# A change to a kernel

A Trainium2 kernel in raw Bass. Each change is traced through the code before it is run; then its result is given, and at the end why.

## The inputs

From the reference program:

~~~python
D_MODEL = 2048
BATCH = 1
SEQ = 256
DEPTH = 2
N_MIXERS = 2
HEAD_DIM = 64
N_HEADS = D_MODEL // HEAD_DIM
SWA_KV_HEADS = 8
SWA_GROUP = N_HEADS // SWA_KV_HEADS
WINDOW = 128
BLOCK = 128
ROPE_THETA = 500000.0
ROT_DIM = HEAD_DIM // 4
D_FF = int(math.ceil((8 * D_MODEL / 3) / 256) * 256)
N_SWA = (DEPTH + 1) // 2
N_FOX = DEPTH // 2
RMS_EPS = 1e-6
kernel_name = "hybrid_swa_sink_fox_swiglu_sandwich"
_drawn_inputs = setup_inputs
def setup_inputs(seed: int = 0) -> dict:
    key = jax.random.key(seed)
    ks = jax.random.split(key, 10)
    f32 = jnp.float32
    x = jax.random.normal(ks[0], (BATCH, SEQ, D_MODEL), f32)
    positions = jnp.broadcast_to(jnp.arange(SEQ, dtype=jnp.int32), (BATCH, SEQ)).astype(jnp.int32)
    norm_gains = 1.0 + 0.05 * jax.random.normal(ks[1], (DEPTH, 4, D_MODEL), f32)
    swa_in_dim = (N_HEADS + 2 * SWA_KV_HEADS) * HEAD_DIM
    swa_w_in = jax.random.normal(ks[2], (N_SWA, D_MODEL, swa_in_dim), f32) * D_MODEL ** -0.5
    swa_sinks = 0.5 * jax.random.normal(ks[3], (N_SWA, N_HEADS), f32)
    swa_w_out = jax.random.normal(ks[4], (N_SWA, N_HEADS * HEAD_DIM, D_MODEL), f32) * (N_HEADS * HEAD_DIM) ** -0.5
    fox_in_dim = 3 * N_HEADS * HEAD_DIM + N_HEADS
    fox_w_in = jax.random.normal(ks[5], (N_FOX, D_MODEL, fox_in_dim), f32) * D_MODEL ** -0.5
    fox_b_f = 2.0 + 0.5 * jax.random.normal(ks[6], (N_FOX, N_HEADS), f32)
    fox_w_out = jax.random.normal(ks[7], (N_FOX, N_HEADS * HEAD_DIM, D_MODEL), f32) * (N_HEADS * HEAD_DIM) ** -0.5
    ffn_w_gate_up = jax.random.normal(ks[8], (DEPTH, D_MODEL, 2 * D_FF), f32) * D_MODEL ** -0.5
    ffn_w_down = jax.random.normal(ks[9], (DEPTH, D_FF, D_MODEL), f32) * D_FF ** -0.5
    return {"x": x, "positions": positions, "norm_gains": norm_gains,
            "swa_w_in": swa_w_in, "swa_sinks": swa_sinks, "swa_w_out": swa_w_out,
            "fox_w_in": fox_w_in, "fox_b_f": fox_b_f, "fox_w_out": fox_w_out,
            "ffn_w_gate_up": ffn_w_gate_up, "ffn_w_down": ffn_w_down}
def setup_inputs(seed=0):
    import zlib
    import numpy as np
    out = dict(_drawn_inputs(seed))
    spreads = {}
    factors = {}
    for name, (base, spread) in spreads.items():
        noise = np.random.default_rng([zlib.crc32(name.encode()), seed]).standard_normal(out[name].shape)
        drawn = base * np.exp(spread * noise) if base else spread * noise
        out[name] = __import__('jax').numpy.asarray(drawn.astype(out[name].dtype))
    for name, factor in factors.items():
        out[name] = (out[name] * factor).astype(out[name].dtype)
    return out
~~~

## The kernel

This version passes the check below. Parts that the changes do not touch are left out, as marked.

~~~python
from contextlib import ExitStack
import concourse.bass as bass
import numpy as np
from concourse import mybir
from concourse.alu_op_type import AluOpType as ALU
F32 = mybir.dt.float32
F32R = mybir.dt.float32r
I32 = mybir.dt.int32
ACT = mybir.ActivationFunctionType
AX = mybir.AxisListType
P = 128
D = 2048
SEQ = 256
NT = SEQ // P
KT = D // P
CH = 512
NC_D = D // CH
DH = 64
NH = D // DH
GH = CH // DH
NG = NH // GH
# ... lines 22 to 25 left out
HALF = ROT // 2
# ... lines 27 to 32 left out
UT = 16
STEPS = NT * UT
RING = 24
STAGE = 8
# ... lines 37 to 43 left out
U_SWA_OUT = U_SWA + SWA_UNITS
U_FFN = [U_SWA_OUT + NC_D, 0]
U_FOX = U_FFN[0] + 3 * FG
U_FOX_OUT = U_FOX + FOX_UNITS
U_FFN[1] = U_FOX_OUT + NC_D
U_END = U_FFN[1] + 3 * FG
# ... lines 50 to 74 stand in the diff
X0_REST_STEPS = {1: (24, 26, 28, 30), 2: (27, 29, 31, 32), 3: (24, 26, 28, 30)}
Y_GAIN_STEPS = {2: (23, 28, 30), 4: (23, 27)}
X_STEPS = {1: (8, 11, 14, 18), 2: (11, 13, 15, 19), 3: (8, 11, 14, 18)}
X_REST_STEPS = {1: (10, 13, 16, 20), 2: (8, 12, 15, 20), 3: (10, 13, 16, 20)}
FG_STEPS = dict(split=34, gate=42, copy=44, turn=46, z=48, exp=50, log=52, cumulate=56, read=57)
HIDDEN_TURNED = {(1, 17): (0, 0), (1, 19): (0, 1), (2, 1): (1, 0), (2, 3): (1, 1)}
HIDDEN_HI = {(1, 25): 0, (2, 5): 1}
HIDDEN_LO = {(1, 23): 0, (2, 5): 1}
HIDDEN_LO_LAST = {(1, 23): 0, (2, 9): 1}
# ... lines 84 to 101 stand in the diff
    return s // UT, s % UT
def transposes_in_order():
# ... lines 104 to 116 left out
def build(nc, x, positions, norm_gains, swa_w_in, swa_sinks, swa_w_out,
          fox_w_in, fox_b_f, fox_w_out, ffn_w_gate_up, ffn_w_down, out):
    with ExitStack() as ctx:
        def sb(name, shape, dt=F32):
            return ctx.enter_context(nc.sbuf_tensor(name, shape, dt))
        def sem(name):
            return ctx.enter_context(nc.semaphore(name))
# ... lines 124 to 129 left out
        ident = sb("ident", [P, P])
# ... lines 131 to 153 left out
        KB = 1024
# ... lines 155 to 157 left out
        def at(name, offset, shape, dt=F32):
            return nc.alloc_sbuf_tensor_at(name, shape, dt, offset=base + offset)
        o_t = at("o_t", 0, [P, KT, SEQ])
        stg = at("stg", 16 * KB, [P, NT, CH])
        v_sb = at("v_sb", 20 * KB, [P, NT, CH])
# ... lines 163 to 174 stand in the diff
        h_lo = at("h_lo", 4 * KB, [P, 4, SEQ], F32R)
        h_sb = at("h_sb", 8 * KB, [P, NT, CH])
        h_t = at("h_t", 12 * KB, [P, 4, SEQ])
        diag = at("diag", 40 * KB, [P, P])
        ssq_end = at("ssq_end", 41 * KB, [P, NC_D + 1])
# ... lines 180 to 189 left out
        bank = [ctx.enter_context(nc.psum_tensor(f"bank{b}", [P, CH], F32)) for b in range(8)]
        main = bank[0:4]
        o_ps, tr_ps = bank[2], bank[3]
        gate_ps = bank[4:6]
        pt_ps = bank[6]
        xt_ps = bank[6:8]
        x_ps = [bank[b] for b in (6, 7, 4, 5)]
        x_loaded = [sem(f"x_loaded{n}") for n in range(NT * NC_D)]
        gains_loaded, pos_loaded, sinks_loaded, bf_loaded, sinks_turned = (
            sem(n) for n in ("gains_loaded", "pos_loaded", "sinks_loaded", "bf_loaded", "sinks_turned"))
        consts_made, gains_tr, gains_made, trig_step, rope_made = (sem(n) for n in ("consts_made", "gains_tr", "gains_made", "trig_step", "rope_made"))
        ident_made, rope_part = sem("ident_made"), sem("rope_part")
        raw_loaded = [sem(f"raw_loaded{k}") for k in range(NSTAGE)]
        hi_ready, lo_ready, tile_used = sem("hi_ready"), sem("lo_ready"), sem("tile_used")
# ... lines 204 to 210 stand in the diff
        gate_done, gate_read, up_done, hidden = sem("gate_done"), sem("gate_read"), sem("up_done"), sem("hidden")
        ht_done, ht_last, ht_hi, ht_lo = sem("ht_done"), sem("ht_last"), sem("ht_hi"), sem("ht_lo")
        down_done, y_added, y_squared = sem("down_done"), sem("y_added"), sem("y_squared")
        gb_loaded, post_sum, post_mean, post_rstd = sem("gb_loaded"), sem("post_sum"), sem("post_mean"), sem("post_rstd")
        y_gained, x_new = sem("y_gained"), sem("x_new")
        x_sum = sem("x_sum")
        x_squared, pre_mean, pre_rstd = sem("x_squared"), sem("pre_mean"), sem("pre_rstd")
        xt_done, xt_hi, xt_lo = sem("xt_done"), sem("xt_hi"), sem("xt_lo")
        fg_loaded, fg_hi_made, fg_lo_made, fg_done = sem("fg_loaded"), sem("fg_hi_made"), sem("fg_lo_made"), sem("fg_done")
        zt_read, z_done, z_summed = sem("zt_read"), sem("z_done"), sem("z_summed")
        fz_dve, fz_act, tri_made, cum_done, cum_made, cum_stored = (sem(n) for n in ("fz_dve", "fz_act", "tri_made", "cum_done", "cum_made", "cum_stored"))
        cum_loaded = [sem(f"cum_loaded{k}") for k in range(4)]
        fg_scaled = sem("fg_scaled")
        biased, stored = sem("biased"), sem("stored")
        p_turned, p_stored, pv_pair = sem("p_turned"), sem("p_stored"), sem("pv_pair")
        p_loaded = [sem(f"p_loaded{k}") for k in range(2)]
        first_turned = sem("first_turned")
        first_stored, first_loaded = ([sem(f"first_{name}{k}") for k in range(2)] for name in ("stored", "loaded"))
        diag_made, pe_summed, pe_read, pe_stored = sem("diag_made"), sem("pe_summed"), sem("pe_read"), sem("pe_stored")
        cum_dram = nc.dram_tensor("cum_scratch", (NH, SEQ), F32, kind="Internal").ap()
        p_dram = [nc.dram_tensor(f"p_scratch{m}", (P, 6 * P), F32, kind="Internal").ap() for m in range(HP)]
        first_dram = [nc.dram_tensor(f"first_scratch{m}", (P, 6 * P), F32, kind="Internal").ap() for m in range(HP)]
        def weights(u, i, pr):
# ... lines 234 to 240 stand in the diff
                c = u - U_SWA
                return cols(swa_w_in[0], D + CH * c if c < 2 else CH * (c - 2))
            if u < U_FFN[0]:
                G, half = divmod(kp, 2)
                w = swa_w_out[0][CH * G:CH * (G + 1), bass.ds(CH * n_out, CH)]
                return [w[row:row + PAIR * DH].rearrange("(m d) n -> d m n", d=DH)
                        for row in (PAIR * DH * half, CH // 2 + PAIR * DH * half)]
            if u < U_FOX or u >= U_FFN[1]:
                layer = 0 if u < U_FOX else 1
                g, part = divmod(u - U_FFN[layer], 3)
# ... lines 251 to 256 left out
            if u < U_FOX_OUT:
                c, part = divmod(u - U_FOX, 3)
# ... lines 259 to 275 left out
        def wait_stg_turned(eng, u, i, t):
            if u <= U_FOX:
                if u > 0:
                    eng.wait_ge(tr_done, TR[("qk", 5 if u == U_FOX else 0 if u == 2 else u - 1, t)] + 1)
                return
            c, part = divmod(u - U_FOX, 3)
# ... lines 282 to 307 left out
        def ffn_part(u):
            for layer in range(2):
                if U_FFN[layer] <= u < U_FFN[layer] + 3 * FG:
                    return (layer, *divmod(u - U_FFN[layer], 3))
            return None
# ... lines 313 to 318 left out
        def groups(u, s):
            for v, at_step in ((u - 2, s + 2 * STEPS), (u - 1, s + STEPS), (u, s)):
                G = attended(v)
                if G is not None:
                    tables = (STD, LAST) if G < NG else (FOX, FOX_LAST)
                    yield G, tables[(G + 1) % NG == 0], at_step
        def score_bank(G, h):
            m, a = divmod(h, 2)
            if G == NG - 1 and m >= 2:
                return bank[(5, 7)[a]]
            return bank[((3, 5), (4, 7))[m % 2][a]]
# ... lines 330 to 336 stand in the diff
            first = t * (P + 1)
            return slice(first, first + (t + 1) * P + sink)
        def outputs_read(G, half):
            return 2 * (G - G // NG) + half
        def head_outputs(kp, t):
            if kp // 2 == NG - 1:
                return o_ps[:, :].rearrange("p (k m) -> p k m", k=2)[:, :, tok(t)]
# ... lines 344 to 355 stand in the diff
            if u <= 1:
                return [(0, t) for t in range(NT) if (u, s) == (1, 14 + 6 * t)]
            found = []
            if u < U_FOX and holds_qk(u) and s == (24 if attended(u) is None else QK_ATTENDED):
                found.append((u, 0))
            if s == 4 and (holds_qk(u - 1) and not is_v(u) or u >= U_FOX and is_v(u)):
                found.append((u - 1, 1))
            return found
# ... lines 364 to 368 left out
        def out_chunk(u):
            if U_SWA_OUT <= u < U_FFN[0]:
                return u - U_SWA_OUT
            if U_FOX_OUT <= u < U_FFN[1]:
                return u - U_FOX_OUT
            return None
# ... lines 375 to 380 left out
        def wait_transposed(eng, layer, g, i, t):
            if turned_on_pe(g, t):
                eng.wait_ge(ht_last, layer + 1)
            else:
# ... lines 385 to 392 stand in the diff
                eng.wait_ge(proj_done, mixer_unit(u) + 1 + LOOP_UNITS * i)
            elif ffn[2] < 2:
                eng.wait_ge((gate_done, up_done)[ffn[2]], ffn[0] * FG + ffn[1] + 1 + i)
            else:
                eng.wait_ge(down_done, NC_D * (ffn[0] * FG + ffn[1]) + n + 1 + NC_D * i)
        def x_part(b, t, q):
            k = NT * q + t if b == 0 else NC_D * t + q
            return NT * NC_D * b + k, x_ps[k % NC_D]
# ... lines 401 to 414 stand in the diff
        def _(sp):
            def load_x(t, q):
                sp.dma_start(x_sb[:, t, col(q)], x[0, tok(t), col(q)]).then_inc(x_loaded[2 * q + t], 16)
            def store_probabilities(G, m):
                sp.wait_ge(first_turned, HP * G + m + 1)
                if G > 0:
                    sp.wait_ge(first_loaded[m % 2], 64 * (2 * (G - 1) + m // 2 + 1))
                sp.dma_start(first_dram[m], first_blocks[m % 2][:, :, :].rearrange("p b r -> p (b r)")).then_inc(first_stored[m % 2], 16)
            def load_probabilities(G, m):
                sp.wait_ge(first_stored[m % 2], 16 * (2 * G + m // 2 + 1))
                if G > 0 or m > 1:
                    sp.wait_ge(pv_done, 2 * G + m // 2)
                blocks = first_dram[m].rearrange("(a j) (b r) -> b j a r", a=P // Q, b=P // Q)
                for b in range(P // Q):
# ... lines 429 to 440 stand in the diff
                        load_x(pr % 2, pr // 2)
                    pair = u * (UT // PAIR) + pr
# ... lines 443 to 457 left out
            for t in range(NT):
                for q in range(NC_D):
                    if (t, q) == (1, ON_PE):
                        continue
                    if (t, q) == (1, NC_D - 1):
                        for h in range(2):
                            sp.wait_ge(x_new, 8 * 3 + 4 * t + q + h)
                            sp.dma_start(out[0, tok(t), half(h)], x_sb[:, t, half(h)]).then_inc(stored, 16)
                        continue
                    sp.wait_ge(x_new, 8 * 3 + 4 * t + q + (0 if t and q > ON_PE else 1))
                    sp.dma_start(out[0, tok(t), col(q)], x_sb[:, t, col(q)]).then_inc(stored, 16)
            sp.wait_ge(stored, 16 * NT * NC_D)
            sp.wait_ge(pe_stored, 16)
        @block.scalar
        def _(act):
# ... lines 473 to 498 left out
            def read_projection(u, i, t):
                wait_swept(act, u, i, t)
                n = out_chunk(u)
                if n is not None:
                    ps = out_bank(u, t)
                    nc.scalar.activation(y_sb[:, t, col(n)], ps[:, :], ACT.Identity)
                    nc.scalar.activation(ps[:, :], ps[:, :], ACT.Square,
                                         accum_out=ssq[:, t, n:n + 1]).then_inc(proj_read, 1)
                    return
                act.wait_ge(pre_rstd, (0 if u < U_FOX else 4) + t + 1)
                if is_v(u):
                    if u >= U_FOX + 3:
                        act.wait_ge(pv_done, 2 * (NG + (u - U_FOX) // 3) + 2 * i)
                    dst = v_sb[:, t, :]
                else:
                    wait_stg_turned(act, u, i, t)
                    dst = stg[:, t, :]
                src = out_bank(u, t)[:, :]
                if 0 < u < U_FOX and not is_v(u):
                    dst = dst.rearrange("p (h a d) -> p a h d", a=2, d=DH)
                    src = src.rearrange("p (a h d) -> p a h d", a=2, d=DH)
                nc.scalar.activation(dst, src, ACT.Identity, scale=pre_r[:, t:t + 1]).then_inc(proj_read, 1)
            def read_queries(u, t):
                act.wait_ge(tr_done, TR[("qk", u, t)] + 1)
                nc.scalar.activation(q_t[:, :, tok(t)], turn_bank(u, t)[:, :].rearrange("p (k m) -> p k m", k=GH // 2),
                                     ACT.Identity).then_inc(tr_read, 1)
            def exponentials(G, i, j):
# ... lines 526 to 528 left out
                if sink:
                    act.wait_ge(sink_set, HP * G + j // 2 + 1)
                b = j % 4
                for t in range(NT):
                    cols = columns(t, sink)
# ... lines 534 to 542 stand in the diff
                nc.scalar.activation(o_t[:, bass.ds(first, 2), :], o_ps[:, :].rearrange("p (k m) -> p k m", k=2),
                                     ACT.Identity).then_inc(o_read, 1)
            def o_heads(layer, kp, t):
                G, g4 = divmod(kp, 2)
                if G == NG - 1:
                    act.wait_ge(pv_done, 2 * (NG * layer + G) + g4 + 1)
# ... lines 549 to 551 left out
                if t == 1:
                    act.wait_ge(tile_used, UT * last + 2 * kp + 2)
                else:
                    wait_swept(act, last, 0, t)
                nc.scalar.activation(a_hi[:, 2 * kp:2 * kp + 2, tok(t)], head_outputs(kp, t), ACT.Identity).then_inc(ot_hi[t], 1)
            def forget_gate(s):
                if s == FG_STEPS["split"]:
                    act.wait_ge(fg_scaled, 1)
                    nc.scalar.activation(fg_hi, fg_raw[:, :, :], ACT.Identity).then_inc(fg_hi_made, 1)
                if s == FG_STEPS["exp"]:
                    act.wait_ge(fz_dve, 2)
                    nc.scalar.activation(fz[:, 2], fz[:, 1], ACT.Exp).then_inc(fz_act, 1)
                    act.wait_ge(fz_act, 1)
                    nc.scalar.activation(fz[:, 3], fz[:, 2], ACT.Ln, bias=1.0).then_inc(fz_act, 1)
# ... lines 566 to 572 stand in the diff
                    if u + 1 in (U_SWA_OUT, U_FOX_OUT) and s in EARLY_O:
# ... lines 574 to 587 stand in the diff
                        if u < U_FOX:
                            for v, t in qk_copied(u, s):
# ... lines 590 to 597 stand in the diff
                            read_output(G, i, when["out"][at_step])
                    if ffn:
                        layer, g, part = ffn
                        f = layer * FG + g
                        if part == 1 and s in (0, 2):
# ... lines 603 to 609 left out
                        if (part, s) in HIDDEN_HI:
                            t = HIDDEN_HI[part, s]
                            wait_transposed(act, layer, g, i, t)
                            nc.scalar.activation(h_hi[:, :, tok(t)], hidden_transposed(g, t), ACT.Identity).then_inc(ht_hi, 1)
# ... lines 614 to 631 left out
            def squares_of_y(b, t, n):
# ... lines 633 to 635 left out
                nc.scalar.activation(main[n][:, :], y_sb[:, t, col(n)], ACT.Square, accum_out=to).then_inc(y_squared, 1)
# ... lines 637 to 660 left out
        def _(dve):
            def rest_tile(u, i, j):
# ... lines 663 to 665 left out
                src, hi, lo = stage[:, n % STAGE, :], ring_hi[:, n % RING, :].bitcast(F32), ring_lo[:, n % RING, :]
# ... lines 667 to 671 left out
            def x_rests(b, t, q):
                n, ps = x_part(b, t, q)
                dve.wait_ge(xt_hi, n + 1)
                hi = a_hi[:, 4 * q:4 * q + 4, tok(t)].bitcast(F32)
# ... lines 676 to 694 left out
            def y_gain(b, t, q):
                dve.wait_ge(gb_loaded, 16 * b)
                if b % 2:
                    dve.wait_ge(proj_read, 2 * mixer_unit((U_FFN[0] if b == 1 else U_FFN[1]) - NC_D + q) + t + 1)
                else:
                    dve.wait_ge(y_squared, 8 * (b // 2 - 1) + 4 * t + q + (2 if (b, t, q) == (4, 1, 3) else 1))
                nc.vector.tensor_tensor(y_sb[:, t, col(q)], y_sb[:, t, col(q)], g_b[:, col(q)], ALU.mult).then_inc(y_gained, 1)
# ... lines 702 to 707 left out
            def read_transposed(u, i, t):
# ... lines 709 to 711 left out
                nc.vector.tensor_copy(dst[:, :, tok(t)], turn_bank(u, t)[:, :].rearrange("p (k m) -> p k m", k=GH // 2)).then_inc(tr_read, 1)
            def turn_keys(u, i, a):
                if a == 0:
                    dve.wait_ge(proj_read, 2 * mixer_unit(u) + 2 + 6 * i)
# ... lines 716 to 721 left out
            def turn_queries(u, i, half):
                if half == 0:
                    dve.wait_ge(proj_read, 2 * mixer_unit(u) + 1 + 6 * i)
# ... lines 725 to 730 left out
            def turn_probabilities(G, i, m):
                dve.wait_ge(normed, GH * G + 2 * m + 2 + GH * i)
                if G < NG:
                    blocks, turned = first_blocks[m % 2], first_turned
                    if 2 * G + m // 2 > 0:
                        dve.wait_ge(first_stored[m % 2], 16 * (2 * G + m // 2))
                else:
                    blocks, turned = p_blocks, p_turned
                    n = HP * (G - NG) + m
                    if n > 0:
                        dve.wait_ge(p_stored, 16 * n + 16 * HP * i)
                pair = prob[:, 2 * m % 4:2 * m % 4 + 2, :]
                nc.vector.transpose(blocks[:, :, 0:2 * Q].rearrange("p b (h i) -> p h b i", i=Q),
                                    pair[:, :, columns(0)].rearrange("p h (b j) -> p h b j", j=Q))
                nc.vector.transpose(blocks[:, :, 2 * Q:6 * Q].rearrange("p b (h t i) -> p h t b i", t=2, i=Q),
                                    pair[:, :, columns(1)].rearrange("p h (t b j) -> p h t b j", t=2, j=Q)).then_inc(turned, 1)
            def masked_max(G, i, j):
                n = GH * G + j
                m, a = divmod(j, 2)
# ... lines 750 to 758 stand in the diff
                else:
                    dve.wait_ge(biased, n - GH * NG + 1 + GH * i)
# ... lines 761 to 768 left out
                last.then_inc(row_maxed, 1)
                dve.wait_ge(row_maxed, n + 1 + GH * i)
                nc.vector.tensor_scalar(neg_mx[:, j, :], row_mx[:, j, :], -1.0, None, ALU.mult).then_inc(maxed, 1)
            def normalise(G, i, m):
# ... lines 773 to 775 left out
                dve.wait_ge(den_inverted, HP * G + m + 1 + HP * i)
                for a in range(2):
# ... lines 778 to 781 left out
                    last.then_inc(normed, 1)
# ... lines 783 to 820 left out
                nc.vector.tensor_scalar(cum_t[:, :], gate_ps[0][0:NH, 0:SEQ], -1.0 / SCALE, None, ALU.mult).then_inc(cum_made, 1)
            def unit(u, i):
# ... lines 823 to 832 stand in the diff
                            y_gain(b, 0, (s - 7) // 4)
                        if s == 17:
                            y_mean(b, 0)
                            y_gain(b, 0, NC_D - 1)
# ... lines 837 to 855 left out
                    if ffn is None:
                        for v, t in qk_copied(u, s):
                            if v == 0 or v >= U_FOX:
# ... lines 859 to 865 stand in the diff
                            part = (u - U_FOX) % 3
                            if part == 1 and s in KEYS_TURNED:
                                turn_keys(u - 1, i, KEYS_TURNED.index(s))
                            if part == 1 and s in QUERIES_TURNED:
                                turn_queries(u, i, QUERIES_TURNED.index(s))
                        if U_FOX <= u <= U_FOX + 1:
                            forget_gate(s + STEPS * (u - U_FOX))
                        if s + STEPS * (u - U_FOX) == FG_STEPS["read"]:
                            read_cumulated()
                    for G, when, at_step in groups(u, s):
                        for j in when["maxima"].get(at_step, ()):
# ... lines 877 to 884 stand in the diff
                        if (part, s) in ((1, 17), (2, 1)):
                            t = 0 if part == 1 else 1
                            dve.wait_ge(gate_read, 2 * f + t + 1 + 2 * i)
                            wait_swept(dve, u if part == 1 else u - 1, i, t)
                            nc.vector.scalar_tensor_tensor(out=h_sb[:, t, :], in0=main[2 + t][:, :], scalar=pre_r[:, t:t + 1],
# ... lines 890 to 914 left out
            def add_y(u, f, i, g, k):
# ... lines 916 to 918 left out
                if u == U_END - 1 and k == 2 * NC_D - 1:
                    dve.wait_ge(y_added, 8 * (f - 1) + k + 1)
                    for h in range(2):
                        dst = y_sb[:, t, half(h)]
                        nc.vector.tensor_tensor(dst, main[n][:, h * CH // 2:(h + 1) * CH // 2], dst, ALU.add).then_inc(y_added, 1)
# ... lines 924 to 970 left out
            for h in range(2):
                part = slice(h * HALF, (h + 1) * HALF)
# ... lines 973 to 994 left out
        def _(pool):
# ... lines 996 to 1048 left out
            def store_probabilities(c, m):
                pool.wait_ge(p_turned, HP * c + m + 1)
                pool.dma_start(p_dram[m], p_blocks[:, :, :].rearrange("p b r -> p (b r)")).then_inc(p_stored, 16)
            def load_probabilities(c, m):
                pool.wait_ge(p_stored, 16 * (HP * c + m + 1))
                if m < 2:
                    pool.wait_ge(pv_done, 2 * (NG + c))
                elif m == 2:
                    pool.wait_ge(pv_pair, 2 * c + 1)
                else:
                    pool.wait_ge(pv_done, 2 * (NG + c) + 1)
                blocks = p_dram[m].rearrange("(a j) (b r) -> b j a r", a=P // Q, b=P // Q)
                for b in range(P // Q):
                    pool.dma_start(p_f[Q * b:Q * (b + 1), m % 2, :, :, :].rearrange("p a n i -> p a (n i)"), blocks[b]).then_inc(p_loaded[m % 2], 16)
# ... lines 1063 to 1070 stand in the diff
                pb = prob[:, j % 4, :]
                later = pb[:, columns(1)]
                nc.gpsimd.tensor_tensor(pb[:, columns(0)], cb[:, 0:P], mask[:, 0, :], ALU.add)
                nc.gpsimd.tensor_copy(later[:, 0:P], cb[:, 0:P])
                nc.gpsimd.tensor_tensor(later[:, P:SEQ], cb[:, P:SEQ], mask[:, 2, :], ALU.add).then_inc(biased, 1)
                if n + 4 < GH * NG:
                    pool.wait_ge(biased, n + 1)
                    load_cum((n + 4) // GH, (n + 4) % GH)
# ... lines 1079 to 1094 left out
            for layer in range(2):
                pool.wait_ge(pv_done, 2 * NG * (layer + 1))
                load_gains(2 * layer + 1)
                for b in (2 * layer + 1, 2 * layer + 2):
                    post(b, 0)
                    if b == 2:
                        pool.wait_ge(tile_used, UT * U_FOX)
# ... lines 1102 to 1109 left out
                if layer == 0:
# ... lines 1111 to 1118 left out
                    for j in range(4):
                        load_cum(0, j)
# ... lines 1121 to 1130 stand in the diff
                        load_probabilities(c, 0)
                        store_probabilities(c, 1)
                        bias(c, 6)
                        bias(c, 7)
# ... lines 1135 to 1139 left out
        def _(pe):
# ... lines 1141 to 1155 left out
            def free_tr(n, i):
                if n >= 1:
                    pe.wait_ge(tr_read, n + TR_LOOP * i)
            def transpose_qk(u, i, t):
                if u < U_FOX:
                    pe.wait_ge(roped, 2 * max(u - 1, 0) + t + 1)
                else:
# ... lines 1163 to 1170 stand in the diff
                last.then_inc(tr_done, 1)
            def scores(G, i, m):
                n = GH * G + 2 * m
                if m == 0:
                    pe.wait_ge(tr_read, TR[("qk", qk_unit(G), 1)] + 1 + TR_LOOP * i)
# ... lines 1176 to 1178 left out
                if maxed_before:
                    pe.wait_ge(row_maxed, maxed_before + GH * i)
                b = G if G < NG else m
                for lo, hi, keys in ((0, P, P), (P, SEQ, SEQ)):
                    for a in range(2):
                        rows = slice(DH * a, DH * (a + 1))
# ... lines 1185 to 1199 stand in the diff
                    pe.wait_ge(proj_read, 2 * mixer_unit(qk_unit(G) + 1) + 2 + 6 * i)
                if m == 2 and (G + 1) % NG == 0:
                    for t in range(NT):
# ... lines 1203 to 1228 stand in the diff
            def hidden_transposes(f, t):
                pe.wait_ge(hidden, 2 * f + t + 1)
                for k in range(4):
                    last = nc.tensor.transpose(xt_ps[t][:, k * P:(k + 1) * P], h_sb[:, t, k * P:(k + 1) * P], ident[:, :])
# ... lines 1233 to 1253 left out
                nc.tensor.matmul(dst[0:NH, P:SEQ], fz[:, 4, 1, :], tri[:, :], start=False, stop=True).then_inc(cum_done, 1)
            def input_block(u, t, j):
# ... lines 1256 to 1262 stand in the diff
                if ffn is None:
                    m = mixer_unit(u)
                    if j == 0:
                        if u == U_FOX:
                            pe.wait_ge(y_added, 8 * (FG - 1) + 4 + t + 1)
                            pe.wait_ge(y_squared, 4 + t + 1)
# ... lines 1269 to 1275 stand in the diff
                            pe.wait_ge(proj_read, 2 * (m - 1) + t + 1 + 6 * i)
                    return out_bank(u, t)
                layer, g, part = ffn
                f = layer * FG + g
                if part < 2:
                    n = 2 * part + t
                    if j == 0:
                        if g > 0:
                            pe.wait_ge(y_added, 8 * (f - 1) + 4 + n + 1 + 8 * i)
                        elif part == 0:
                            pe.wait_ge(proj_read, 2 * mixer_unit(U_FFN[layer] - 1) + t + 1)
# ... lines 1287 to 1296 left out
            def unit(u, i):
                ffn = ffn_part(u)
                down = ffn is not None and ffn[2] == 2
                for s in range(STEPS):
# ... lines 1301 to 1307 stand in the diff
                        n = first * UT + OUT_TILES.index((c, j))
                    if t == 0:
# ... lines 1310 to 1318 left out
                    if t == 1:
                        last.then_inc(tile_used, 1)
# ... lines 1321 to 1326 left out
                    for G, when, at_step in reversed(list(groups(u, s))):
                        for m in when["scores"].get(at_step, ()):
                            scores(G, i, m)
# ... lines 1330 to 1337 stand in the diff
                        if s + STEPS * (u - U_FOX) == FG_STEPS["gate"]:
                            forget_gate()
                        if s + STEPS * (u - U_FOX) == FG_STEPS["turn"]:
# ... lines 1341 to 1360 left out
            nc.tensor.transpose(tr_ps[:, 0:P], gains_in[:, :], ident[:, :]).then_inc(gains_tr, 1)
# ... lines 1362 to 1379 left out
~~~

## The check

Each version is built for the chip and then run in the instruction-level simulator with its race detector on. The run must end, and the outputs must be finite and agree with the reference within bounds. A version can fail by a data race, a semaphore race, a deadlock, NaN or inf, wrong values, a read of memory that it has not written, or a refusal by the build. The simulator fills memory that was never written with NaN and refuses most reads of bytes that still belong to an earlier tile.

## Change 1, to the kernel above

~~~diff
--- before.py
+++ after.py
@@ -50,25 +50,21 @@
 STD = dict(scores={6: (0, 1), 22: (2, 3)},
            maxima={6: (0, 1), 8: (2, 3), 22: (4, 5), 24: (6, 7)},
            exps={7: 0, 8: 1, 10: 2, 11: 3, 23: 4, 24: 5, 26: 6, 27: 7},
-           scaled={9: 0, 13: 1, 25: 2, 29: 3}, turned={},
+           scaled={9: 0, 13: 1, 25: 2, 29: 3},
+           stored={12: 0, 16: 1, 28: 2, 32: 3}, loaded={20: 0, 24: 1, 40: 2, 44: 3},
            pv={42: (0, 1), 60: (2, 3)}, out={43: 0, 61: 1})
 LAST = dict(scores={6: (0, 1), 24: (2,), 31: (3,)},
             maxima={6: (0, 1), 8: (2, 3), 24: (4, 5), 31: (6, 7)},
             exps={7: 0, 8: 1, 10: 2, 11: 3, 25: 4, 26: 5, 32: 6, 33: 7},
             scaled={10: 0, 14: 1, 28: 2, 35: 3},
-            turned={15: 0, 17: 1, 19: 2, 21: 3, 33: 4, 35: 5, 38: 6, 40: 7},
-            pv={32: (0, 1), 43: (2, 3)}, out={})
+            stored={12: 0, 16: 1, 28: 2, 36: 3}, loaded={20: 0, 24: 1, 40: 2, 48: 3},
+            pv={42: (0, 1), 60: (2, 3)}, out={})
 FOX = dict(scores={14: (0, 1), 34: (2, 3)},
            maxima={14: (0, 1), 20: (2, 3), 34: (4, 5), 40: (6, 7)},
            exps={15: 0, 16: 1, 21: 2, 22: 3, 35: 4, 36: 5, 41: 6, 42: 7},
-           scaled={19: 0, 25: 1, 39: 2, 45: 3}, turned={},
+           scaled={19: 0, 25: 1, 39: 2, 45: 3},
            pv={49: (0,), 60: (1,), 69: (2,), 80: (3,)}, out={61: 0, 81: 1})
-FOX_LAST = dict(scores={14: (0, 1), 34: (2, 3)},
-                maxima={14: (0, 1), 16: (2, 3), 34: (4, 5), 36: (6, 7)},
-                exps={15: 0, 16: 1, 18: 2, 19: 3, 35: 4, 36: 5, 38: 6, 39: 7},
-                scaled={17: 0, 21: 1, 37: 2, 41: 3},
-                turned={22: 0, 24: 1, 26: 2, 28: 3, 46: 4, 48: 5, 50: 6, 52: 7},
-                pv={43: (0, 1), 60: (2, 3)}, out={})
+FOX_LAST = dict(FOX, out={})
 QK_ATTENDED = 22
 HP = GH // 2
 X0_STEPS = {1: (22, 24, 26, 28), 2: (25, 27, 29, 31), 3: (22, 24, 26, 28)}
@@ -84,18 +80,20 @@
 Q = 32
 KEYS_TURNED = (1, 4, 7, 13)
 QUERIES_TURNED = (18, 22)
-P_STORED = {12: 0, 16: 1, 28: 2, 32: 3}
-P_LOADED = {20: 0, 24: 1, 40: 2, 44: 3}
 EARLY_O = {20: (0, 0), 22: (1, 0), 24: (2, 0), 28: (0, 1), 30: (1, 1)}
-LATE_O = {0: [(2, 1)], 3: [(3, 0), (3, 1)], 14: [(4, 0), (4, 1)], 30: [(5, 0), (5, 1)],
-          34: [(6, 0), (6, 1)], 44: [(7, 0), (7, 1)]}
+LATE_O = {0: [(2, 1)], 3: [(3, 0), (3, 1)], 14: [(4, 0), (4, 1)], 31: [(5, 0), (5, 1)],
+          44: [(6, 0), (6, 1)], 62: [(7, 0), (7, 1)]}
 LATE_O_FOX = {0: [(2, 1)], 4: [(3, 0), (3, 1)], 8: [(4, 0), (4, 1)], 10: [(5, 0), (5, 1)],
-              14: [(6, 0), (6, 1)], 34: [(7, 0), (7, 1)]}
+              30: [(6, 0), (6, 1)], 50: [(7, 0), (7, 1)]}
 OUT_PHASES = ((0, 0, 0, 6), (0, 1, 0, 6), (0, 0, 6, 8), (0, 1, 6, 8), (1, 0, 0, 8), (1, 1, 0, 8),
-              (0, 0, 8, 10), (0, 1, 8, 10), (1, 0, 8, 10), (1, 1, 8, 10), (0, 0, 10, 12), (0, 1, 10, 12), (1, 0, 10, 12), (1, 1, 10, 12),
-              (0, 0, 12, 16), (0, 1, 12, 16), (1, 0, 12, 16), (1, 1, 12, 16))
+              (0, 0, 8, 10), (0, 1, 8, 10), (1, 0, 8, 10), (1, 1, 8, 10), (2, 0, 0, 10), (2, 1, 0, 10),
+              (0, 0, 10, 12), (0, 1, 10, 12), (1, 0, 10, 12), (1, 1, 10, 12), (2, 0, 10, 12), (2, 1, 10, 12),
+              (0, 0, 12, 16), (0, 1, 12, 16), (1, 0, 12, 16), (1, 1, 12, 16), (2, 0, 12, 16), (2, 1, 12, 16))
 OUT_STEPS = [(c, t, j) for c, t, first, end in OUT_PHASES for j in range(first, end)]
 OUT_TILES = [(c, j) for c, t, j in OUT_STEPS if t == 0]
+INTERLEAVED = 3
+OUT_READ = {77: (0, 0), 81: (0, 1), 85: (1, 0), 89: (1, 1), 93: (2, 0), 97: (2, 1)}
+OUT_GAIN = {84: (0, 0), 88: (1, 0), 92: (0, 1), 98: (1, 1), 102: (0, 2), 106: (1, 2)}
 def step_order(s, first=False):
     if first:
         return s // 4 % 2, s // 8 * 4 + s % 4
@@ -163,12 +161,10 @@
         k_t = at("k_t", 24 * KB, [P, GH // 2, SEQ])
         q_t = at("q_t", 28 * KB, [P, GH // 2, SEQ])
         prob = at("prob", 32 * KB, [P, 4, 3 * P + NT])
-        prob_t = at("prob_t", 38 * KB + 256, [P, 4, 3 * P])
         cum_b = at("cum_b", 44 * KB + 256, [P, 4, SEQ])
         p_f = at("p_f", 38 * KB + 256, [P, 2, P // Q, 6, Q])
         p_blocks = at("p_blocks", 12 * KB, [P, P // Q, 6 * Q])
-        first_prob_t = at("first_prob_t", 44 * KB + 768, [P, 4, 3 * P])
-        first_blocks = [at("first_blocks0", 13 * KB, [P, P // Q, 6 * Q]), at("first_blocks1", 10 * KB, [P, P // Q, 6 * Q])]
+        first_blocks = [at("first_blocks0", 44 * KB + 768, [P, P // Q, 6 * Q]), at("first_blocks1", 47 * KB + 768, [P, P // Q, 6 * Q])]
         y_sb = at("y_sb", 16 * KB, [P, NT, D])
         g_b = at("g_b", 32 * KB, [P, D])
         h_hi = at("h_hi", 0, [P, 4, SEQ], F32R)
@@ -204,7 +200,7 @@
         proj_done, proj_read, roped = sem("proj_done"), sem("proj_read"), sem("roped")
         tr_done, tr_read, qk_turned = sem("tr_done"), sem("tr_read"), sem("qk_turned")
         scored, row_maxed, maxed, exped = sem("scored"), sem("row_maxed"), sem("maxed"), sem("exped")
-        pt_done, pt_read, pv_done = sem("pt_done"), sem("pt_read"), sem("pv_done")
+        pv_done = sem("pv_done")
         sink_set, den_inverted, normed, o_read = (sem(n) for n in ("sink_set", "den_inverted", "normed", "o_read"))
         ot_hi = [sem(f"ot_hi{t}") for t in range(NT)]
         ot_lo = [sem(f"ot_lo{t}") for t in range(NT)]
@@ -234,7 +230,7 @@
             def cols(w, first, row=0):
                 return w[row + pr * PAIR * P:row + (pr + 1) * PAIR * P, bass.ds(first, CH)].rearrange("(k p) n -> p k n", p=P)
             n_out, kp = out_chunk(u), pr
-            if n_out is not None and n_out < 2:
+            if n_out is not None and n_out < INTERLEAVED:
                 n_out, j = OUT_TILES[UT * n_out + PAIR * pr]
                 kp = j // PAIR
             if u < U_SWA_OUT:
@@ -330,7 +326,7 @@
         def out_bank(u, t):
             if u == 1:
                 return main[2 + t]
-            return bank[3 + t] if out_chunk(u) == 1 else main[t]
+            return {1: bank[3 + t], 2: bank[6 + t]}.get(out_chunk(u), main[t])
         def turn_bank(u, t):
             return bank[4] if (u, t) == (0, 1) else pt_ps
         def columns(t, sink=False):
@@ -344,12 +340,6 @@
             return o_t[:, 2 * kp:2 * kp + 2, tok(t)]
         def head_slot(G, m, a):
             return 2 * m + a
-        def turned_by_dma(G):
-            return (G + 1) % NG != 0
-        def p_number(G, j):
-            return GH * (G // NG) + j
-        def turned_columns(G):
-            return first_prob_t if G < NG else prob_t
         def holds_qk(u):
             return u in (0, 2, 3, 4, 5)
         def qk_transposed(u, s):
@@ -385,8 +375,9 @@
                 eng.wait_ge(ht_done, 2 * (layer * FG + g) - layer + t + 1 + 2 * i)
         def wait_swept(eng, u, i, t, n=0):
             ffn = ffn_part(u)
-            if t == 1 and out_chunk(u) == 0:
-                eng.wait_ge(tile_used, UT * u + 28)
+            n_out = out_chunk(u)
+            if t == 1 and n_out is not None and n_out < INTERLEAVED:
+                eng.wait_ge(tile_used, UT * (u - n_out) + 40 + 4 * n_out)
             elif t == 1:
                 eng.wait_ge(tile_used, UT * u + (4 * (n + 1) if ffn and ffn[2] == 2 else UT) + LT * i)
             elif ffn is None:
@@ -401,14 +392,6 @@
         def y_gain_count(b, t, q):
             k = NT * q + t if b % 2 else NC_D * t + q
             return 8 * (b - 1) + k + 1
-        pt_before, qk_before = {}, {}
-        for u in range(U_FFN[1]):
-            for s in range(STEPS):
-                for G, when, at_step in groups(u, s):
-                    if at_step in when["turned"]:
-                        qk_before[G, when["turned"][at_step]] = len(pt_before)
-                for v, t in qk_transposed(u, s):
-                    pt_before[v, t] = len(qk_before)
         ENDS = {U_FFN[0] - 1: 1, U_FOX - 1: 2, U_FFN[1] - 1: 3, U_END - 1: 4}
         block = ctx.enter_context(nc.Block())
         @block.sync
@@ -429,12 +412,12 @@
                     sp.dma_start(p_f[Q * b:Q * (b + 1), m % 2, :, :, :].rearrange("p a n i -> p a (n i)"), blocks[b]).then_inc(first_loaded[m % 2], 16)
             def carry_probabilities(u, pr):
                 v, s = (u - 1, 4 * pr - 12) if pr > 2 else (u - 2, 4 * pr + 20)
-                for G in range(NG - 1):
-                    at_step = STEPS * (v - 3 - G) + s
-                    if at_step in P_STORED:
-                        store_probabilities(G, P_STORED[at_step])
-                    if at_step in P_LOADED:
-                        load_probabilities(G, P_LOADED[at_step])
+                for G in range(NG):
+                    when, at_step = (STD, LAST)[G == NG - 1], STEPS * (v - 3 - G) + s
+                    if at_step in when["stored"]:
+                        store_probabilities(G, when["stored"][at_step])
+                    if at_step in when["loaded"]:
+                        load_probabilities(G, when["loaded"][at_step])
             def unit(u, i):
                 for pr in range(UT // PAIR):
                     if u == 0 and pr != 1:
@@ -534,9 +517,6 @@
                     last = nc.scalar.activation(prob[:, b, cols], prob[:, b, cols], ACT.Exp, bias=neg_mx[:, j, t:t + 1],
                                                 accum_out=den[:, j, t:t + 1])
                 last.then_inc(exped, 1)
-            def read_probabilities(G, i, j):
-                act.wait_ge(pt_done, p_number(G, j) + 1)
-                nc.scalar.activation(turned_columns(G)[:, j % 4, :], pt_ps[:, 0:3 * P], ACT.Identity).then_inc(pt_read, 1)
             def read_output(G, i, g4):
                 act.wait_ge(pv_done, 2 * G + g4 + 1 + 2 * i)
                 first = 4 * (G % NG) + 2 * g4 + 4 * i
@@ -566,7 +546,7 @@
             def unit(u, i):
                 ffn = ffn_part(u)
                 for s in range(STEPS):
-                    if s == 0 and u > 1 and ffn_part(u - 1) is None and out_chunk(u - 1) != 0:
+                    if s == 0 and u > 1 and ffn_part(u - 1) is None and out_chunk(u - 1) not in range(INTERLEAVED):
                         read_projection(u - 1, i, 1)
                     if u == 0 and s in (4, 10):
                         read_projection(0, i, s // 10)
@@ -574,14 +554,15 @@
                         o_heads(0 if u < U_FOX else 1, *EARLY_O[s])
                     if ffn is None:
                         n = out_chunk(u)
-                        if n in (0, 1):
+                        if n is not None:
                             for kp, t in (LATE_O if u < U_FOX else LATE_O_FOX).get(STEPS * n + s, ()):
                                 o_heads(0 if u < U_FOX else 1, kp, t)
-                            if n == 1 and s in (20, 24):
-                                read_projection(u - 1, i, (s - 20) // 4)
-                            if n == 1 and s == 28:
-                                read_projection(u, i, 0)
-                        elif u > 0 and s == (30 if u == 1 else 16):
+                            if STEPS * n + s in OUT_READ:
+                                c, t = OUT_READ[STEPS * n + s]
+                                read_projection(u - n + c, i, t)
+                        if n == INTERLEAVED and s == 16:
+                            read_projection(u, i, 0)
+                        elif n is None and u > 0 and s == (30 if u == 1 else 16):
                             read_projection(u, i, 0)
                         if U_FOX <= u <= U_FOX + 1:
                             forget_gate(s + STEPS * (u - U_FOX))
@@ -590,8 +571,6 @@
                                 if v > 0:
                                     read_queries(v, t)
                     for G, when, at_step in groups(u, s):
-                        if at_step in when["turned"]:
-                            read_probabilities(G, i, when["turned"][at_step])
                         if at_step in when["exps"]:
                             exponentials(G, i, when["exps"][at_step])
                         if at_step in when["out"]:
@@ -750,9 +729,7 @@
                 dve.wait_ge(scored, n + 1 + GH * i)
                 b = j % 4
                 if G < NG:
-                    if n >= GH * (NG - 1) + 4:
-                        dve.wait_ge(pt_done, p_number(G, j - 4) + 1)
-                    elif n >= 4:
+                    if n >= 4:
                         dve.wait_ge(first_turned, (n - 4) // 2 + 1)
                     init = sinks[:, GH * G + 4 * a + m:GH * G + 4 * a + m + 1]
                     add = mask[:, :, :].rearrange("p a b -> p (a b)")
@@ -823,10 +800,8 @@
                 ffn = ffn_part(u)
                 for s in range(STEPS):
                     n = out_chunk(u)
-                    if n == 2 and s in (2, 4):
-                        y_gain(1 if u < U_FOX else 3, (s - 2) // 2, 0)
-                    if n in (2, 3) and s in (6, 10):
-                        y_gain(1 if u < U_FOX else 3, (s - 6) // 4, n - 1)
+                    if n is not None and STEPS * n + s in OUT_GAIN:
+                        y_gain(1 if u < U_FOX else 3, *OUT_GAIN[STEPS * n + s])
                     if u in ENDS:
                         b = ENDS[u]
                         if b % 2 == 0 and s in (7, 11, 15):
@@ -859,7 +834,7 @@
                                 read_transposed(v, i, t)
                         if u + 1 in (U_SWA_OUT, U_FOX_OUT) and s in EARLY_O:
                             o_rests(0 if u < U_FOX else 1, *EARLY_O[s])
-                        if n in (0, 1):
+                        if n is not None:
                             for kp, t in (LATE_O if u < U_FOX else LATE_O_FOX).get(STEPS * n + s, ()):
                                 o_rests(0 if u < U_FOX else 1, kp, t)
                         if U_FOX <= u < U_FOX_OUT:
@@ -877,8 +852,7 @@
                             masked_max(G, i, j)
                         if at_step in when["scaled"]:
                             normalise(G, i, when["scaled"][at_step])
-                            if turned_by_dma(G):
-                                turn_probabilities(G, i, when["scaled"][at_step])
+                            turn_probabilities(G, i, when["scaled"][at_step])
                     if ffn:
                         layer, g, part = ffn
                         f = layer * FG + g
@@ -1063,8 +1037,8 @@
             def bias(c, j):
                 n = GH * c + j
                 pool.wait_ge(cum_loaded[j % 4], 16 * (GH // 4 * c + j // 4 + 1))
-                if n < 4 or c == NG - 1 and j >= 4:
-                    pool.wait_ge(pt_done, GH + max(j - 3, 0))
+                if n < 4:
+                    pool.wait_ge(first_turned, HP * NG)
                 else:
                     pool.wait_ge(p_turned, (n - 4) // 2 + 1)
                 cb = cum_b[:, j % 4, :]
@@ -1121,10 +1095,6 @@
                     for c in range(NG):
                         for j in range(4):
                             bias(c, j)
-                        if c == NG - 1:
-                            for j in range(4, GH):
-                                bias(c, j)
-                            break
                         store_probabilities(c, 0)
                         bias(c, 4)
                         bias(c, 5)
@@ -1163,8 +1133,6 @@
                     pe.wait_ge(proj_read, 2 * mixer_unit(u) + t + 1 + 6 * i)
                 if u > 0:
                     free_tr(TR[("qk", u, t)], i)
-                if pt_before[u, t]:
-                    pe.wait_ge(pt_read, pt_before[u, t])
                 src = stg[:, t, :]
                 for k in range(GH // 2):
                     last = nc.tensor.transpose(turn_bank(u, t)[:, k * P:(k + 1) * P], src[:, k * P:(k + 1) * P], ident[:, :])
@@ -1185,15 +1153,6 @@
                         last = nc.tensor.matmul(score_bank(G, 2 * m + a)[:, lo:lo + keys], q_t[rows, m, lo:hi], k_t[rows, b, 0:keys], start=True, stop=True)
                         if lo:
                             last.then_inc(scored, 1)
-            def transpose_p(G, i, j):
-                n = GH * G + j
-                pe.wait_ge(normed, n + 1 + GH * i)
-                if p_number(G, j):
-                    pe.wait_ge(pt_read, p_number(G, j))
-                pe.wait_ge(tr_read, qk_before[G, j])
-                for k in range(3):
-                    last = nc.tensor.transpose(pt_ps[:, k * P:(k + 1) * P], prob[:, j % 4, k * P + (k > 0):][:, 0:P], ident[:, :])
-                last.then_inc(pt_done, 1)
             def times_v(G, i, m):
                 n = GH * G + 2 * m
                 if m == 0 and G >= NG:
@@ -1203,26 +1162,22 @@
                         pe.wait_ge(ot_lo[t], 8 * (G // NG) + 7)
                 elif m % 2 == 0 and n > 0:
                     pe.wait_ge(o_read, outputs_read(G, m // 2) + 2 * i)
-                for part, (lo, hi) in enumerate(((0, 2 * P), (2 * P, 3 * P))):
+                for part in range(2):
                     for a in range(2):
-                        if part == 0 and not turned_by_dma(G):
-                            pe.wait_ge(pt_read, p_number(G, 2 * m + a) + 1)
-                        elif part == 0 and a == 0 and G < NG:
+                        if part == 0 and a == 0 and G < NG:
                             pe.wait_ge(first_loaded[m % 2], 64 * (2 * G + m // 2 + 1))
                         elif part == 0 and a == 0:
                             pe.wait_ge(p_loaded[m % 2], 64 * (2 * (G - NG) + m // 2 + 1) + 128 * i)
                         v0 = DH * (2 * G + a) if G < NG else DH * (2 * m + a)
                         dst = o_ps[DH * a:DH * (a + 1), SEQ * (m % 2) + P * part:SEQ * (m % 2 + 1)]
-                        if not turned_by_dma(G):
-                            p = turned_columns(G)[:, (2 * m + a) % 4, lo:hi]
-                        elif part == 0:
+                        if part == 0:
                             p = p_f[:, m % 2, :, a:3 + 2 * a:2 + a, :].rearrange("p a t i -> p t a i")
                         else:
                             p = p_f[:, m % 2, :, 3 + 2 * a, :]
                         last = nc.tensor.matmul(dst, v_sb[:, part, v0:v0 + DH], p, start=part == 0, stop=part == 1)
                 if m % 2:
                     last.then_inc(pv_done, 1)
-                elif G >= NG and turned_by_dma(G):
+                elif G >= NG:
                     last.then_inc(pv_pair, 1)
             def qk_unit(G):
                 return 2 + G if G < NG else U_FOX + 3 * (G - NG) + 1
@@ -1256,7 +1211,7 @@
                 b = {0: 0, U_FFN[0]: 1, U_FOX: 2, U_FFN[1]: 3}.get(u)
                 if b is not None and j % 4 == 0:
                     pe.wait_ge(xt_lo, x_part(b, t, j // 4)[0] + 1)
-                if out_chunk(u) in (0, 1) and j % 2 == 0:
+                if out_chunk(u) in range(INTERLEAVED) and j % 2 == 0:
                     pe.wait_ge(ot_lo[t], 8 * (0 if u < U_FOX else 1) + j // 2 + 1)
             def accumulator(u, i, t, j):
                 ffn = ffn_part(u)
@@ -1269,7 +1224,9 @@
                         elif out_chunk(u) == 1:
                             pe.wait_ge(row_maxed, GH * (NG - 1) + 4 if u < U_FOX else 2 * GH * NG)
                         elif out_chunk(u) == 2:
-                            pe.wait_ge(proj_read, 2 * (m - 2) + t + 1)
+                            pe.wait_ge(row_maxed, GH * NG if u < U_FOX else 2 * GH * NG)
+                        elif out_chunk(u) == 3:
+                            pe.wait_ge(proj_read, 2 * (m - 3) + t + 1)
                         elif u == 2:
                             pe.wait_ge(proj_read, t + 1)
                         elif u > 2:
@@ -1301,7 +1258,7 @@
                     v = u
                     t, j = step_order(s, u <= 1)
                     n = u * UT + j
-                    if out_chunk(u) in (0, 1):
+                    if out_chunk(u) in range(INTERLEAVED):
                         first = u - out_chunk(u)
                         c, t, j = OUT_STEPS[STEPS * out_chunk(u) + s]
                         v = first + c
@@ -1330,8 +1287,6 @@
                     for G, when, at_step in groups(u, s):
                         for m in when["pv"].get(at_step, ()):
                             times_v(G, i, m)
-                        if at_step in when["turned"]:
-                            transpose_p(G, i, when["turned"][at_step])
                     if ffn is None:
                         for v, t in qk_transposed(u, s):
                             transpose_qk(v, i, t)
~~~

### Trace

1. Hunks in order.
 - Step tables: `turned` goes; `stored`/`loaded` come in for STD and LAST; LAST's pv moves to 42 and 60; `FOX_LAST = dict(FOX, out={})`.
 - LATE_O tables, OUT_PHASES (three chunks), INTERLEAVED, OUT_READ and OUT_GAIN.
 - SBUF: `prob_t` and `first_prob_t` go; `first_blocks` moves to 44K+768 and 47K+768.
 - Semaphores `pt_done` and `pt_read` go.
 - `weights`, `out_bank` (chunk 2 on banks 6 and 7), `wait_swept`, `carry_probabilities` over all NG.
 - ACT and DVE reads and gains; `masked_max` waits; `bias` waits; the pool's c==3 break goes; `transpose_p` goes; `times_v`; accumulator waits.

2. OUT_PHASES. The first six lengths are 6+6+2+2+8+8=32, then 4×2=8 (40), 10+10 (60), 6×2=12 (72), 6×4=24 (96) = 3×32. The t=0 and t=1 phases run in the same order, so `OUT_TILES` (48 entries) is also the order of `tile_used`. Every phase has even bounds, so pairs `OUT_TILES[UT*n_out+PAIR*pr]` stay whole. The longest span between a tile's t=0 and t=1 use is 10, below RING=24.

3. `wait_swept` for t=1: `UT * (u - n_out) + 40 + 4 * n_out`. By step 72, 36 tiles have passed t=1; the last phases add 4 each, giving 40, 44 and 48 for chunks 0, 1, 2. The formula matches. Reads at 77/81/85/89/93/97 follow PE's last sweeps at 75/79/83/87/91/95.

4. Can ACT block at 77 before making a tile that PE needs? PE's (0,15) is tile 39 and step 77 is past tile 38 even with no lead. Ordinary units sweep 16 tiles by step 15 and are read at 16, so the lead is at least 8. At step 49 PE needs tile 29 against 24 plus lead. No cycle there.

5. Banks. Chunk 1 on banks 3 and 4 waits row_maxed 28, which is heads 0 to 3 of G=3 in banks 3,5,4,7; later heads use 5 and 7. Chunk 2 on 6 and 7 waits `GH * NG`=32, all heads, due at PE step 40; maxima end at 31. Bank 6 also holds query and key turns, whose readers are waited for by `scores` through `tr_read` before this. For FOX both wait 64, with the last maximum at at_step 40, out step 8. Chunk 3 reuses banks 0 and 1 with `2 * (m - 3) + t + 1`, chunk 0's own count, as reads go out in order (0,0),(0,1),(1,0). The increment sits on the Square, the last access to the bank.

6. `first_blocks` is 4·192·4=3072 bytes each: 44K+768 to 50K+768, exactly the old 6 KiB of `first_prob_t`. `cum_b` (44K+256 to 48K+256) overlaps it, but the pool's `load_cum` follows `pv_done, 2 * NG`, which stands behind `first_loaded` and so behind `first_stored`. `p_f` ends at 38K+256+6K=44K+256, below. The old spots at 10K and 13K are just vacated. Other buffers that might sit here early are in left-out lines.

7. G=3 through DRAM. Attended in unit 6: store(3,0) at 12 waits first_loaded[0] ≥ 64·(4+0+1)=320, met by load(2,0). Store(3,2) needs 384, met by load(2,2), at_step 40 of G=2, step 8 of this unit. Turn m=2 waits first_stored[0] ≥ 16·(6+1)=112, met by store(3,0). Load(3,0) at 20 waits pv_done ≥ 6, that is G=2's second pv at step 28; SP only stalls there at tile 32, while PE needs tile 30 at step 60. Load(3,2) at 40 waits pv_done 7, met by pv at 42; SP is then at tile 42 and PE at tiles 20 to 29. So times_v at 60 finds its data. The steps 36 and 48 give u=8, pr=4 and 7, which `carry_probabilities` maps correctly. The line that calls it is left out; whether it has a unit bound is not shown.

8. `masked_max` for n=28: `(28-4)//2+1`=13, G=3 m=0 turned (scaled at 10); n=30: 14, m=1 (scaled at 14). Maxima come at 24 and 31. Both `prob` reuses are ordered by the turn that replaced `pt_done`.

9. o_ps for G=3 is not copied out. times_v m=2 waits `ot_lo[t]` ≥ 7, kp 6, made at LATE_O 44 after pv at 42; m=2 is at 60. kp 7 at 62 precedes j=14 in the phases at 72. kp 5 at 31 follows G=2's out at 61−32=29, and j=10 is used at 60. FOX: m=1 at out step 28, kp 6 at 30, m=2 at 37, m=3 at 48, kp 7 at 50. In order.

10. FOX c=3. `bias` n<4 waits first_turned 16, all SWA turns; others wait p_turned `(n-4)//2+1`, e.g. 13 for n=28, c=3's m=0. load(3,2) waits pv_pair 7, and `elif G >= NG` now supplies it from G=7, m=0. load(3,3) waits pv_done 15. `p_blocks` (12K to 15K) overlaps o_t slots 12 to 14, which G=7 never writes since its heads stay in o_ps.

11. y_sb (16K to 32K) overlays v_sb, k_t and q_t. The first write, at 77, follows PE's step 75, after pv at 60 (48 for FOX). g_b (32K to 40K) overlays prob and part of p_f; its load follows pv_done 8 or 16. Gains 84(0,0), 88(1,0), 92(0,1), 98, 102, 106 come in the order `NT * q + t` of `y_gain_count`, each after its read; q=3 follows at step 113.

12. `dst` and `p` in `times_v` for the last groups take the STD path: same v0, same p_f pattern, written by four DMAs before first_loaded or p_loaded. END transposes into banks 6 and 7 depend on x_new, hence on every chunk's read.

13. Nothing found breaks. The riskiest new access is the chunk 2 sum in banks 6 and 7, closed by `pe.wait_ge(row_maxed, GH * NG if u < U_FOX else 2 * GH * NG)` together with the scores' wait on `tr_read`. What remains is the unseen caller of `carry_probabilities` and unseen neighbours of `first_blocks`. The forecast is a pass.

Verdict before the run: it passes the check (chance of passing: 77 in 100).

### Result

The version passed the check.

## Why change 1 passed

A near version failed with a data race:

~~~text
RaceCondition: Single-core race (core 0)
WRITE(o_t_49) without proper synchronization with prior op READ(first_blocks1_59) that updates first_stored1 to 112, but this WRITE only waited on first_stored1 >= 96. The prior op is SDMA packets on HWDGE queue of SP (qSPDynamicHW) engines 0,1,2,3,4,5,6,7,8,9,10,11,12,13,14,15 (#149 on engine 0).
Prior Instruction I-395 :  SP DMACopy wait:S[first_loaded1]>=320 out=[dt.float32@first_scratch1_set:[[768, 128], [1, 768]]] in=[dt.float32@first_blocks1_59_set:[[768, 128], [1, 768]]] queue=qSPDynamicHW mode=Copy oob_is_err=True cce_op=AluOpType.bypass single_packet=False ant_dge_precooked=True  update:S[first_stored1]+=16
[cut]
~~~

From that version to this one:

~~~diff
--- before.py
+++ after.py
@@ -165,5 +165,5 @@
         p_f = at("p_f", 38 * KB + 256, [P, 2, P // Q, 6, Q])
         p_blocks = at("p_blocks", 12 * KB, [P, P // Q, 6 * Q])
-        first_blocks = [at("first_blocks0", 13 * KB, [P, P // Q, 6 * Q]), at("first_blocks1", 10 * KB, [P, P // Q, 6 * Q])]
+        first_blocks = [at("first_blocks0", 44 * KB + 768, [P, P // Q, 6 * Q]), at("first_blocks1", 47 * KB + 768, [P, P // Q, 6 * Q])]
         y_sb = at("y_sb", 16 * KB, [P, NT, D])
         g_b = at("g_b", 32 * KB, [P, D])
~~~

The weak place is where group 3's turned blocks sit, since `carry_probabilities` now covers `range(NG)`. Group 2's second output goes to `bass.ds(first, 2)` with first = 4·2 + 2 = 10, so `o_t` bytes 10 KiB to 12 KiB.

The near version kept `first_blocks1` at `10 * KB`, 3072 bytes, over `o_t` slots 10 to 12. The message names the read: the DMA into `first_scratch1` that waits first_loaded1 ≥ 320 = 64·(2·2+0+1) and raises first_stored1 to 112 = 16·7. That is `store_probabilities(3, 1)`. The write to `o_t` is likely group 2's `read_output` with g4 = 1. Its `pv_done` of 6 carries only the store behind group 2's own load, 16·(4+1+1) = 96. Nothing makes it follow the next store.

`at("first_blocks1", 47 * KB + 768` takes the blocks out of `o_t`, into the 6144 bytes that `first_prob_t` left. The earlier kernel was safe at 10 KiB because `turned_by_dma` kept group 3 off this path, so the last store was the one to 96.

The rule, from message and code: an engine's write over bytes that a DMA reads must be ordered after that DMA's completion, and the count of an earlier DMA does not show it.

On a chip. No chip run of this version is shown, and a pass in the simulator leaves that open.

The trace in hindsight. The forecast was right. Step 6 comes nearest: it counts 3072 bytes and the vacated 6 KiB correctly, but only notes that the old spots "are just vacated". It never asks who writes 10 KiB to 12 KiB, though step 10 makes that very check for `p_blocks` against `o_t`. Step 13 ranks the banks 6 and 7 sum as riskiest; the near run points to the block placement instead. Steps 4 (ACT's lead), 7 (the caller of `carry_probabilities`) and 12 (the `x_new` dependence) rest partly on left-out lines. The pass settles, for the simulator, those and step 6's doubt about unseen neighbours of `first_blocks`.

To carry over. When a change sends one more group through a staging buffer that overlays an output buffer, list which earlier group's output still lands on those bytes, and check whether that write waits for the added group's DMA count or only for the previous one.
